# A change to a kernel

A Trainium2 kernel in Tile for eight cores. Each change is traced through the code before it is run; then its result is given, and at the end why.

## The inputs

From the reference program:

~~~python
D_MODEL = 1024
BATCH = 1
SEQ = 512
DEPTH = 2
N_MIXERS = 4
EXPAND = 2
D_INNER = EXPAND * D_MODEL
NORM_EPS = 1e-6
ROPE_THETA = 10000.0
Q_BLOCK = 128
A_HEADS = 16
A_HEAD_DIM = D_INNER // A_HEADS
A_IDX_HEADS = 16
A_IDX_DIM = 64
A_TOPK_MAX = 256
A_SPLITS = (A_HEADS * A_HEAD_DIM, A_HEAD_DIM, A_HEAD_DIM, A_IDX_HEADS * A_IDX_DIM, A_IDX_DIM, A_IDX_HEADS, D_INNER)
B_HEADS = 16
B_HEAD_DIM = D_INNER // B_HEADS
B_CONFIGS = ((128, 1), (512, 4), (2048, 16))
C_HEADS = 8
C_QK_DIM = D_MODEL // C_HEADS
C_V_DIM = D_INNER // C_HEADS
C_CHUNK = 128
C_SPLITS = (C_HEADS * C_QK_DIM, C_HEADS * C_QK_DIM, D_INNER, D_INNER)
D_HEADS = 16
D_K_DIM = D_INNER // D_HEADS
D_V_DIM = D_INNER // D_HEADS
D_CHUNK = 64
kernel_name = "hybrid_dsa_dilated_retnet_hgrn2_trunk"
_drawn_inputs = setup_float32
def setup_float32(seed: int = 0) -> dict:
    key = jax.random.key(0)
    ks = jax.random.split(key, 13)
    a_cols = sum(A_SPLITS)
    c_cols = sum(C_SPLITS)
    na, nb_, nc, nd = (_n_layers_of(m) for m in range(N_MIXERS))
    def w(k, shape, fan_in):
        return jax.random.normal(k, shape, jnp.float32) * (fan_in ** -0.5)
    return {
        "x": jax.random.normal(ks[0], (BATCH, SEQ, D_MODEL), jnp.float32),
        "norm_g": 1.0 + 0.02 * jax.random.normal(ks[1], (DEPTH, D_MODEL), jnp.float32),
        "final_g": 1.0 + 0.02 * jax.random.normal(ks[2], (D_MODEL,), jnp.float32),
        "a_w_in": w(ks[3], (na, D_MODEL, a_cols), D_MODEL),
        "a_w_out": w(ks[4], (na, D_INNER, D_MODEL), D_INNER),
        "b_w_in": w(ks[5], (nb_, D_MODEL, 4 * D_INNER), D_MODEL),
        "b_w_out": w(ks[6], (nb_, D_INNER, D_MODEL), D_INNER),
        "c_w_in": w(ks[7], (nc, D_MODEL, c_cols), D_MODEL),
        "c_w_out": w(ks[8], (nc, D_INNER, D_MODEL), D_INNER),
        "d_w_in": w(ks[9], (nd, D_MODEL, 4 * D_INNER), D_MODEL),
        "d_w_out": w(ks[10], (nd, D_INNER, D_MODEL), D_INNER),
        "hgrn_lb_logits": 0.5 * jax.random.normal(ks[11], (DEPTH, D_INNER), jnp.float32),
    }
def setup_float32(seed=0):
    import zlib
    import numpy as np
    out = dict(_drawn_inputs(seed))
    spreads = {}
    factors = {'norm_g': 4.63, 'final_g': 2.786}
    for name, (base, spread) in spreads.items():
        noise = np.random.default_rng([zlib.crc32(name.encode()), seed]).standard_normal(out[name].shape)
        drawn = base * np.exp(spread * noise) if base else spread * noise
        out[name] = __import__('jax').numpy.asarray(drawn.astype(out[name].dtype))
    for name, factor in factors.items():
        out[name] = (out[name] * factor).astype(out[name].dtype)
    return out
def setup_inputs():
    return {k: jnp.asarray(v).astype(jnp.bfloat16) for k, v in setup_float32(0).items()}
~~~

## The kernel

This version passes the check below. Parts that the changes do not touch are left out, as marked.

~~~python
import numpy as np
import ml_dtypes
import concourse.bass as bass
from concourse import mybir
F32 = mybir.dt.float32
F16 = mybir.dt.float16
BF = mybir.dt.bfloat16
ALU = mybir.AluOpType
ACT = mybir.ActivationFunctionType
AX = mybir.AxisListType
G = [list(range(8))]
NIT = 10
WS = 1024.0
def input_shard_spec():
    return {}
def _tables():
    f = (10000.0 ** (-np.arange(0, 128, 2) / 128.0)).astype(np.float32)
    t = np.arange(512).astype(np.float32)
    ang = (t[:, None] * f[None, :]).astype(np.float32)
    c = np.cos(ang.astype(np.float64)).astype(np.float32)
    s = np.sin(ang.astype(np.float64)).astype(np.float32)
    ci, si = c[:, ::2] / WS, s[:, ::2] / WS
# ... lines 23 to 29 left out
        tt = 8 * i + r
# ... lines 31 to 42 left out
    iqrot = np.zeros((128, 2, 512), np.float32)
    for p in range(128):
        j = p % 32
        iqrot[p, 0] = ci[tn, j]
        iqrot[p, 1] = si[tn, j] if p < 64 else -si[tn, j]
    rot1 = np.zeros((128, 2, 512), np.float16)
    for p in range(128):
        rot1[p, 0] = c[tk, p % 64]
        rot1[p, 1] = s[tk, p % 64]
    b1 = np.zeros((128, 2, 512), np.float16)
# ... lines 53 to 69 left out
def kernel(tc, ins, outs):
    nc = tc.nc
    V, S, P, T, Q = nc.vector, nc.scalar, nc.gpsimd, nc.tensor, nc.sync
    tb = {k: nc.inline_tensor(v, name="tb_" + k) for k, v in _tables().items()}
    pid = Q.partition_id()
    x = ins["x"][0]
    aw = ins["a_w_in"][0].rearrange("(k p) c -> p k c", p=128)
    awo = ins["a_w_out"][0].rearrange("(h p) c -> p h c", p=128)
    bw = ins["b_w_in"][0].rearrange("(k p) (g c) -> p k g c", p=128, g=4)
    bwo = ins["b_w_out"][0].rearrange("(h p) c -> p h c", p=128)
    out = outs[0][0]
    with tc.sbuf_pool(name="sb", bufs=1) as sb, tc.sbuf_pool(name="wk", bufs=2) as wk, \
            tc.psum_pool(name="ps", bufs=6) as ps, tc.psum_pool(name="pacc", bufs=2) as pacc:
        def bank(shape=(128, 512), dt=F32, name="p"):
            return ps.tile(list(shape), dt, tag="p", name=name)
        def abank(shape=(128, 512), dt=F32, name="o"):
            return pacc.tile(list(shape), dt, tag="o", name=name)
        share = {"fa": "wl1", "wqk": "xin", "q1": "wq", "q2": "wz", "sz1": "zz", "sqj": "zz", "hgd0": "iqrot", "hgd1": "th",
                 "sz": "xT", "Sm": "iqa", "below": "iqb", "r1": "iqd", "rz": "iqr", "od0": "wiqh", "od1": "wiql", "fo": "xo",
                 "cs": "qd", "vT1": "qst", "v1": "zd", "htok": "wq", "h2": "zz", "qh10": "kall", "pTa": "xh", "pTb": "wkv",
                 "m0": "wik", "m1": "wikh", "m2": "wikl", "e00": "xoh", "e01": "iqh", "e10": "iql", "e11": "vall",
                 "qh00": "Wh", "qh01": "Wl", "qh11": "kc", "dg10": "Sn", "dg11": "junk", "oz10": "mb", "oz11": "cm",
                 "self_": "wiq", "selb": "wiqp", "qsw": "iqr", "iqp": "wiqh", "qr": "wiql", "oz": "wiq", "b1": "zst"}
        def st(shape, dt, name):
            return sb.tile(list(shape), dt, name=name, tag=share.get(name, name))
        def gate(tile_ap, dep_ap):
            P.tensor_copy(tile_ap, dep_ap)
        idb = st([128, 128], BF, "idb")
        gl = st([16, 128], BF, "gl")
        xo = st([64, 1024], BF, "xo")
        own = st([64, 208], F32, "own")
        xin = st([128, 4, 1024], BF, "xin")
        wkv = st([128, 8, 256], BF, "wkv")
        wik = st([128, 8, 80], BF, "wik")
        wiq = st([128, 8, 128], BF, "wiq")
        iqrot = st([128, 2, 512], F32, "iqrot")
        qrot = st([128, 2, 64], F32, "qrot")
        misc = st([128, 776], BF, "misc")
        cm = st([64, 512], BF, "cm")
        wq = st([128, 8, 256], BF, "wq")
        wz = st([128, 8, 256], BF, "wz")
        Q.dma_start(out=idb[:], in_=tb["ident"][:, :])
        Q.dma_start(out=gl[:], in_=ins["norm_g"][:, :].rearrange("l (k p) -> (l k) p", p=128))
        Q.dma_start(out=xo[:], in_=x.rearrange("(i c) d -> c i d", c=8)[bass.ds(pid, 1), :, :].rearrange("c i d -> (c i) d"))
        xr = x.rearrange("(a p) d -> p a d", p=128)
        Q.dma_start(out=wik[:], in_=aw[:, :, 3328:3408])
        Q.dma_start(out=xin[:, :, 0:512], in_=xr[:, :, 0:512])
        Q.dma_start(out=wiq[:], in_=aw[:, :, bass.ds(pid * 128 + 2304, 128)])
        Q.dma_start(out=xin[:, :, 512:1024], in_=xr[:, :, 512:1024])
        Q.dma_start(out=wkv[:], in_=aw[:, :, 2048:2304])
        Q.dma_start(out=own[:], in_=tb["own"][bass.ds(pid, 1), :, :].rearrange("c i d -> (c i) d"))
        Q.dma_start(out=iqrot[:], in_=tb["iqrot"][:, :, :])
        Q.dma_start(out=misc[:], in_=tb["misc"][:, :])
        Q.dma_start(out=wq[:], in_=aw[:, :, bass.ds(pid * 256, 256)])
        Q.dma_start(out=wz[:], in_=aw[:, :, bass.ds(pid * 256 + 3408, 256)])
        Q.dma_start(out=cm[:], in_=tb["cm"][bass.ds(pid, 1), :, :].rearrange("c i d -> (c i) d"))
        Q.dma_start(out=qrot[:], in_=tb["qrot"][bass.ds(pid, 1), :, :, :].rearrange("c p a i -> (c p) a i"))
        id16 = st([128, 128], F16, "id16")
        idf = st([64, 64], F32, "idf")
        onesb = st([128, 128], BF, "onesb")
        ones16 = st([128, 128], F16, "ones16")
        onesf = st([128, 128], F32, "onesf")
        mhalf = st([128, 1], F32, "mhalf")
        P.memset(onesb[:], 1.0)
        P.memset(onesf[:], 1.0)
        P.memset(ones16[:], 1.0)
        P.memset(mhalf[:], -0.5)
        P.tensor_copy(id16[:], idb[:])
        P.tensor_copy(idf[:], idb[0:64, 0:64])
        pg = bank([128, 16], BF)
        T.transpose(pg[:], gl[:], idb[0:16, 0:16])
        gf = st([128, 2, 8], F32, "gf")
        V.tensor_copy(gf[:].rearrange("p l k -> p (l k)"), pg[:])
        gs = st([128, 8], F32, "gs")
        V.tensor_scalar(gs[:], gf[:, 0, :], WS, None, ALU.mult)
        pxo = bank([128, 8, 64], BF)
        for k in range(8):
            T.transpose(pxo[:, k, :], xo[:, k * 128:(k + 1) * 128], idb[0:64, 0:64])
        xoT = st([128, 8, 64], F16, "xoT")
        S.copy(xoT[:], pxo[:])
        sq = st([64, 1024], F32, "sqj")
        ssq = st([64, 1], F32, "ssq")
        S.activation(sq[:], xo[:], ACT.Square, accum_out=ssq[:])
        xoh = st([128, 8, 64], F16, "xoh")
        V.tensor_tensor(xoh[:], xoT[:], gf[:, 0, :].unsqueeze(2).to_broadcast([128, 8, 64]), ALU.mult)
        def wsplit(w, n, nm):
            wh = st([128, 8, n], F16, nm + "h")
            wl = st([128, 8, n], F16, nm + "l")
            V.tensor_tensor(wh[:], w[:], gs[:].unsqueeze(2).to_broadcast([128, 8, n]), ALU.mult)
            for k in range(8):
                V.scalar_tensor_tensor(wl[:, k, :], w[:, k, :], gs[:, k:k + 1], wh[:, k, :], ALU.mult, ALU.subtract)
            return wh, wl
        wikh, wikl = wsplit(wik, 80, "wik")
        ms = st([64, 1], F32, "ms")
        V.tensor_scalar(ms[:], ssq[:], 1.0 / 1024, 1e-6, ALU.mult, ALU.add)
        rst = st([64, 1], F32, "rst")
        P.tensor_tensor(rst[:], ms[:], mhalf[0:64, :], ALU.pow)
        wiqp = st([128, 8, 128], BF, "wiqp")
        for t in range(2):
            P.tensor_copy(wiqp[:].rearrange("p k (t h j) -> p k t h j", t=2, h=2)[:, :, t, :, :], wiq[:].rearrange("p k (h t j) -> p k t h j", h=2, t=2)[:, :, t, :, :])
        xT = st([128, 8, 8, 64], F16, "xT")
        xh = st([128, 8, 8, 64], F16, "xh")
        def xpose(k):
            px = bank([128, 512], BF)
            for a in range(4):
                T.transpose(px[:, a * 128:(a + 1) * 128], xin[:, a, k * 128:(k + 1) * 128], idb[:])
            S.copy(xT[:, k, :, :], px[:].rearrange("p (i c) -> p c i", c=8))
        for k in range(4):
            xpose(k)
        pk2 = bank([64, 80])
        n = 0
        for k in range(8):
            for w_ in (wikh, wikl):
                T.matmul(pk2[:], xoT[:, k, :], w_[:, k, :], start=(n == 0), stop=(n == 15))
                n += 1
        for k in range(4, 8):
            xpose(k)
        wiqh, wiql = wsplit(wiqp, 128, "wiq")
        pk = bank([64, 256])
        for k in range(8):
            T.matmul(pk[:], xoh[:, k, :], wkv[:, k, :], start=(k == 0), stop=(k == 7))
        piq = bank([128, 512])
        n = 0
        for k in range(8):
            for w_ in (wiqh, wiql):
                T.matmul(piq[:], w_[:, k, :], xT[:, k, :, :], start=(n == 0), stop=(n == 15))
                n += 1
        ro = st([64, 192], F32, "ro")
        V.tensor_scalar(ro[:], own[:, 0:192], rst[:], None, ALU.mult)
        def rope_tok(dst, src, cos, sin, d, nm):
            ta = st([64, 2 * d], F32, nm + "a")
            tb_ = st([64, 2 * d], F32, nm + "b")
            cb = cos.unsqueeze(1).to_broadcast([64, 2, d])
            V.tensor_tensor(ta[:].rearrange("p (t j) -> p t j", t=2), src.rearrange("p (t j) -> p t j", t=2), cb, ALU.mult)
            V.tensor_tensor(tb_[:, 0:d], src[:, d:2 * d], sin, ALU.mult)
            V.tensor_tensor(tb_[:, d:2 * d], src[:, 0:d], sin, ALU.mult)
            V.tensor_tensor(dst[:, 0:d], ta[:, 0:d], tb_[:, 0:d], ALU.subtract)
            V.tensor_tensor(dst[:, d:2 * d], ta[:, d:2 * d], tb_[:, d:2 * d], ALU.add)
# ... lines 208 to 226 left out
        V.tensor_tensor(ta[:], piq[:], iqrot[:, 0, :], ALU.mult)
        V.tensor_tensor(tb2[0:64, :], piq[64:128, :], iqrot[64:128, 1, :], ALU.mult)
        V.tensor_tensor(tb2[64:128, :], piq[0:64, :], iqrot[0:64, 1, :], ALU.mult)
        iqr = st([128, 512], F32, "iqr")
        V.tensor_tensor(iqr[:], ta[:], tb2[:], ALU.add)
        iqh = st([128, 8, 64], F16, "iqh")
        S.copy(iqh[:].rearrange("p c i -> p (c i)"), iqr[:])
        iql = st([128, 8, 64], F16, "iql")
        V.tensor_tensor(iql[:].rearrange("p c i -> p (c i)"), iqr[:], iqh[:].rearrange("p c i -> p (c i)"), ALU.subtract)
        for k in range(8):
            V.tensor_scalar(xh[:, k, :, :], xT[:, k, :, :], gf[:, 0, k:k + 1], None, ALU.mult)
        kall = st([128, 8, 3, 64], F16, "kall")
        vall = st([128, 4, 128], F16, "vall")
        iqd = st([128, 2, 8, 64], F16, "iqd")
        with tc.collective(replica_groups=G, shared_outs=[kall[:], vall[:]], sems=2, stream="e1a") as cc:
            n1 = cc.remote_dma_broadcast_einops(kall[:], kT[:], remote_sem=cc.sems[0], repeat="R p a i -> S p R a i")
            n2 = cc.remote_dma_broadcast_einops(vall[:], vst[:], remote_sem=cc.sems[1], repeat="R (k i) f -> S (R i) k f", sizes=dict(k=4, i=16))
            cc.wait_inc(cc.sems[0], n1, acquire=[kall[:]])
            cc.wait_inc(cc.sems[1], n2, acquire=[vall[:]])
        with tc.collective(replica_groups=G, shared_outs=[iqd[:]], sems=1, stream="e1b") as cc:
            tot = 0
            for hl, src in ((0, iqh), (1, iql)):
                for t in range(2):
                    tot += cc.remote_dma_broadcast_einops(
                        iqd[hl * 64 + t * 32:hl * 64 + t * 32 + 32, :, :, :], src[t * 64:t * 64 + 64, :, :],
                        remote_sem=cc.sems[0], rearrange="R (h j) S i -> S j h R i", sizes=dict(h=2, j=32))
            cc.wait_inc(cc.sems[0], tot, acquire=[iqd[:]])
        qst = st([128, 2, 8, 64], F16, "qst")
        zst = st([128, 2, 8, 64], F16, "zst")
        for w_, dst in ((wq, qst), (wz, zst)):
            for h in range(2):
                pq = bank([128, 512])
                for k in range(8):
                    T.matmul(pq[:], w_[:, k, h * 128:(h + 1) * 128], xh[:, k, :, :], start=(k == 0), stop=(k == 7))
                S.copy(dst[:, h, :, :].rearrange("p c i -> p (c i)"), pq[:])
        qd = st([128, 8, 2, 64], F16, "qd")
        zd = st([128, 8, 2, 64], F16, "zd")
        with tc.collective(replica_groups=G, shared_outs=[qd[:], zd[:]], sems=2, stream="e2") as cc:
            n1 = cc.remote_dma_broadcast_einops(qd[:], qst[:], remote_sem=cc.sems[0], rearrange="R p h S i -> S p R h i")
            n2 = cc.remote_dma_broadcast_einops(zd[:], zst[:], remote_sem=cc.sems[1], rearrange="R p h S i -> S p R h i")
            cc.wait_inc(cc.sems[0], n1, acquire=[qd[:]])
            cc.wait_inc(cc.sems[1], n2, acquire=[zd[:]])
        self_ = st([64, 4, 128], F32, "self_")
        P.tensor_copy(self_[:], misc[0:64, 0:512].rearrange("p (b q) -> p b q", b=4))
        piw = bank([128, 4, 16])
        for b in range(4):
            T.matmul(piw[:, b, :], self_[:, b, :], iwr[:], start=True, stop=True)
        iwm = st([128, 4, 2, 8], F32, "iwm")
        V.tensor_tensor(iwm[:], piw[:].rearrange("p b (r g) -> p b g r", g=2),
                        misc[:, 768:776].unsqueeze(1).unsqueeze(1).to_broadcast([128, 4, 2, 8]), ALU.mult)
        iwp = st([128, 4, 2], F32, "iwp")
        V.tensor_reduce(iwp[:], iwm[:], AX.X, ALU.add)
# ... lines 279 to 295 left out
        selb = st([64, 4, 2, 128], BF, "selb")
        for g in range(2):
            P.tensor_copy(selb[:, :, g, :], misc[0:64, 0:512].rearrange("p (b q) -> p b q", b=4))
        def kslot(tile, a, nb, lo=0, hi=128):
            return tile[lo:hi, :, a, :].rearrange("p r (k i) -> p k r i", k=4)[:, 0:nb, :, :]
        iqp = st([128, 2, 4, 8, 16], F16, "iqp")
# ... lines 302 to 308 left out
        def score(b, g):
            N = 128 * (b + 1)
            pr = bank([128, 512])
            T.matmul(pr[:, 0:N], iqp[:, g, b, :, :], kslot(kall, 1, b + 1), start=True, stop=False)
            T.matmul(pr[:, 0:N], iqp[0:64, g, b, :, :], kslot(kall, 2, b + 1, 0, 64), start=False, stop=True)
            rh = wk.tile([128, 512], F16, tag="rh", name="rh", bufs=3)
            S.activation(rh[:, 0:N], pr[:, 0:N], ACT.Relu)
            rl = wk.tile([128, 512], F16, tag="rl", name="rl", bufs=3)
            V.scalar_tensor_tensor(rl[:, 0:N], pr[:, 0:N], 0.0, rh[:, 0:N], ALU.max, ALU.subtract)
            rel[(b, g)] = (rh, rl)
        def ssum(n, b, g):
            N = 128 * (b + 1)
            rh, rl = rel[(b, g)]
            T.matmul(psc[:, 0:N], Wh[:, b, g, :], rh[:, 0:N], start=(n == 0), stop=False)
            T.matmul(psc[:, 0:N], Wl[:, b, g, :], rh[:, 0:N], start=False, stop=False)
            T.matmul(psc[:, 0:N], Wh[:, b, g, :], rl[:, 0:N], start=False, stop=(n == 7))
        for n in range(10):
            if n < 8:
                score(*tiles[n])
            if n >= 2:
                ssum(n - 2, *tiles[n - 2])
        wo0 = [sb.tile([128, 4, 1024], BF, name="wo0", tag="wo%d" % j) for j in range(4)]
        wl1 = st([128, 8, 4, 256], BF, "wl1")
        rot1 = st([128, 2, 512], F16, "rot1")
        b1 = st([128, 2, 512], F16, "b1")
        gF = st([64, 1024], BF, "gF")
        for j in range(4):
            gate(wo0[j][0:1, 0, 0:1], iqd[0:1, 0, 0, 0:1])
        gate(wl1[0:1, 0, 0, 0:1], qd[0:1, 0, 0, 0:1])
        gate(rot1[0:1, 0, 0:1], qd[0:1, 0, 0, 0:1])
        for j in range(4):
            for e in range(2):
                Q.dma_start(out=wo0[j][:, e * 2:e * 2 + 2, :], in_=awo[:, j * 4 + e * 2:j * 4 + e * 2 + 2, :])
        for k in range(0, 8, 2):
            for e in range(2):
                Q.dma_start(out=wl1[:, k + e, :, :], in_=bw[:, k + e, :, bass.ds(pid * 256, 256)])
        Q.dma_start(out=rot1[:], in_=tb["rot1"][:, :, :])
        Q.dma_start(out=b1[:], in_=tb["b1"][:, :, :])
        Q.dma_start(out=gF[:], in_=ins["final_g"][:].unsqueeze(0).to_broadcast([64, 1024]))
        lo = st([64, 1], F32, "lo")
# ... lines 349 to 384 left out
        qsw = st([128, 16, 64], F16, "qsw")
        S.copy(qsw[0:64, :, :], qf[64:128, :, :])
        S.copy(qsw[64:128, :, :], qf[0:64, :, :])
        q1 = st([128, 16, 64], F32, "q1")
        q2 = st([128, 16, 64], F32, "q2")
        qr = st([128, 4, 2, 8, 16], F16, "qr")
# ... lines 391 to 395 left out
        zz = st([128, 16, 64], F32, "zz")
        P.tensor_tensor(zz[:], zd[:].rearrange("p r h i -> p (r h) i"), rrow[:].unsqueeze(1).to_broadcast([128, 16, 64]), ALU.mult)
        th = st([128, 16, 64], F32, "th")
        S.activation(th[:], zz[:], ACT.Tanh, scale=0.5)
        sz = st([128, 16, 64], F32, "sz")
        P.tensor_tensor(sz[:], zz[:], th[:], ALU.mult)
        P.tensor_tensor(sz[:], sz[:], zz[:], ALU.add)
        oz = st([128, 16, 64], F16, "oz")
        dgs, pes = {}, {}
        def rows0(b):
            N = 128 * (b + 1)
            dgm = wk.tile([128, 2, 128], BF, tag="dgm", name="dgm", bufs=3)
            for g in range(2):
                pS = bank([128, 512])
                T.matmul(pS[:, 0:N], qr[:, b, g, :, :], kc[:, 0:b + 1, :], start=True, stop=False)
                T.matmul(pS[:, 0:N], selb[:, b, g, :], mb[:, 0:N], start=False, stop=True)
                mx = wk.tile([128, 1], F32, tag="mx", name="mx", bufs=4)
                V.tensor_reduce(mx[:], pS[:, 0:N], AX.X, ALU.max, negate=True)
                V.tensor_scalar(dgm[:, g, :], idb[:], mx[:], None, ALU.mult)
            dgs[b] = dgm
        def cols0(b):
            pe = wk.tile([128, 4, 256], F16, tag="pe", name="pe", bufs=3)
            for k0 in range(0, b + 1, 2):
                nk = min(2, b + 1 - k0)
                pt = bank([128, 2, 256])
                for k in range(k0, k0 + nk):
                    o_ = pt[:, k - k0, :]
                    T.matmul(o_, kc[:, k, :], qr[:, b, :, :, :], start=True, stop=False)
                    T.matmul(o_, mb[:, k * 128:(k + 1) * 128], selb[:, b, :, :], start=False, stop=False)
                    T.matmul(o_, onesb[:], dgs[b][:], start=False, stop=True)
                S.activation(pe[:, k0:k0 + nk, :], pt[:, 0:nk, :], ACT.Exp)
            pes[b] = pe
        def pv0(b):
            po = abank([128, 2, 256])
            for k in range(b + 1):
                T.matmul(po[:, 1, :], ones16[:], pes[b][:, k, :], start=(k == 0), stop=(k == b))
            for k in range(b + 1):
                T.matmul(po[:, 0, :], vall[:, k, :], pes[b][:, k, :], start=(k == 0), stop=(k == b))
            rd = wk.tile([128, 256], F32, tag="rd", name="rd", bufs=2)
            V.reciprocal(rd[:], po[:, 1, :])
            tt = wk.tile([128, 256], F32, tag="tt", name="tt", bufs=2)
            V.tensor_tensor(tt[:], po[:, 0, :], rd[:], ALU.mult)
            V.tensor_tensor(oz[:, :, 16 * b:16 * b + 16], tt[:].rearrange("p (h i) -> p h i", i=16), sz[:, :, 16 * b:16 * b + 16], ALU.mult)
        rows0(3)
        rows0(2)
        cols0(3)
# ... lines 442 to 454 left out
        for a in range(2):
# ... lines 456 to 463 left out
            with tc.collective(replica_groups=G, shared_outs=[hgd[a][:]], sems=1, stream="e3%d" % a) as cc:
                n1 = cc.remote_dma_broadcast_einops(hgd[a][:], hg[a][:], remote_sem=cc.sems[0], repeat="R p k i -> S p R k i")
                cc.wait_inc(cc.sems[0], n1, acquire=[hgd[a][:]])
        def rstd_row(sqt, nm):
            pss = bank([64, 1])
            for k in range(8):
                T.matmul(pss[:], sqt[:, k, :], onesb[:, 0:1], start=(k == 0), stop=(k == 7))
            m_ = st([64, 1], F32, nm + "m")
            V.tensor_scalar(m_[:], pss[:], 1.0 / 1024, 1e-6, ALU.mult, ALU.add)
            r_ = st([64, 1], F32, nm + "r")
            P.tensor_tensor(r_[:], m_[:], mhalf[0:64, :], ALU.pow)
            d_ = st([64, 64], F32, nm + "d")
            V.tensor_scalar(d_[:], idf[:], r_[:], None, ALU.mult)
            pr_ = bank([128, 64])
            T.matmul(pr_[:], onesf[0:64, :], d_[:], start=True, stop=True)
            rr = st([128, 64], F32, nm + "rr")
            V.tensor_copy(rr[:], pr_[:])
            return rr
        r1o = rstd_row(hs, "n1")
        r1 = st([128, 8, 64], F32, "r1")
        with tc.collective(replica_groups=G, shared_outs=[r1[:]], sems=1, stream="e3r") as cc:
            n1 = cc.remote_dma_broadcast_einops(r1[:], r1o[:], remote_sem=cc.sems[0], repeat="R p i -> S p R i")
            cc.wait_inc(cc.sems[0], n1, acquire=[r1[:]])
        wqk = st([128, 8, 2, 2, 128], BF, "wqk")
        for g in range(2):
            for t in range(2):
                P.tensor_copy(wqk[:, :, g, t, :].rearrange("p k (h j) -> p k h j", h=2), wl1[:, :, g, :].rearrange("p k (h t j) -> p k t h j", h=2, t=2)[:, :, t, :, :])
        wo1 = [sb.tile([128, 4, 1024], BF, name="wo1", tag="wo%d" % j) for j in range(4)]
        for j in range(4):
            gate(wo1[j][0:1, 0, 0:1], r1[0:1, 0, 0:1])
            for e in range(2):
                Q.dma_start(out=wo1[j][:, e * 2:e * 2 + 2, :], in_=bwo[:, j * 4 + e * 2:j * 4 + e * 2 + 2, :])
        def hm(k):
            return hgd[k // 4][:, :, k % 4, :].rearrange("p r (k i) -> p k r i", k=4)
        r1k = r1[:].rearrange("p r (k i) -> p k r i", k=4)
        cs = st([128, 2, 512], F16, "cs")
        for a in range(2):
            V.tensor_tensor(cs[:, a, :].rearrange("p (k r i) -> p k r i", k=4, r=8), rot1[:, a, :].rearrange("p (k r i) -> p k r i", k=4, r=8), r1k, ALU.mult)
        rz = st([128, 512], F32, "rz")
        P.tensor_copy(rz[:].rearrange("p (k r i) -> p k r i", k=4, r=8), r1k)
        qkh = []
        for g in range(2):
            ab = []
            for t in range(2):
                pq = bank([128, 512])
                for k in range(8):
                    T.matmul(pq[:], wqk[:, k, g, t, :], hm(k), start=(k == 0), stop=(k == 7))
                e = st([128, 512], F16, "e%d%d" % (g, t))
                S.activation(e[:], pq[:], ACT.Copy, scale=(128.0 ** -0.5 if g == 0 else 1.0))
                ab.append(e)
            m = [st([128, 512], F16, "m%d" % j) for j in range(4)]
            V.tensor_tensor(m[0][:], ab[0][:], cs[:, 0, :], ALU.mult)
            V.tensor_tensor(m[1][:], ab[1][:], cs[:, 1, :], ALU.mult)
            V.tensor_tensor(m[2][:], ab[0][:], cs[:, 1, :], ALU.mult)
            V.tensor_tensor(m[3][:], ab[1][:], cs[:, 0, :], ALU.mult)
            hh = []
            for h in range(2):
# ... lines 521 to 531 left out
        v1 = st([128, 4, 256], F16, "v1")
        vT1 = st([128, 2, 512], F16, "vT1")
# ... lines 534 to 547 left out
        sz1 = st([128, 2, 512], F32, "sz1")
        pT1 = [st([128, 4, 512], F16, "pT" + "ab"[h]) for h in range(2)]
        def rows1(h):
            for b in range(4):
                N = 128 * (b + 1)
                pS = bank([128, 512])
                T.matmul(pS[:, 0:N], qh[h][:, b * 128:(b + 1) * 128], kh[h][:, 0:N], start=True, stop=False)
                T.matmul(pS[:, 0:N], id16[:], b1[:, 0, (3 - b) * 128:512], start=False, stop=True)
                mx = wk.tile([128, 1], F32, tag="mx", name="mx", bufs=4)
                V.tensor_reduce(mx[:], pS[:, 0:N], AX.X, ALU.max, negate=True)
                V.tensor_scalar(dg1[h][:, b, :], idb[:], mx[:], None, ALU.mult)
        def zproj(h):
            pz = bank([128, 512])
            for k in range(8):
                T.matmul(pz[:], wl1[:, k, 3, h * 128:(h + 1) * 128], hm(k), start=(k == 0), stop=(k == 7))
            z1 = wk.tile([128, 512], F32, tag="z1", name="z1")
            V.tensor_tensor(z1[:], pz[:], rz[:], ALU.mult)
            t1 = wk.tile([128, 512], F32, tag="t1", name="t1")
            S.activation(t1[:], z1[:], ACT.Tanh, scale=0.5)
            V.scalar_tensor_tensor(sz1[:, h, :], t1[:], 1.0, z1[:], ALU.add, ALU.mult)
        def cols1(h):
            for k in range(4):
                w = 512 - 128 * k
                pt = bank([128, 512])
                T.matmul(pt[:, 0:w], kh[h][:, k * 128:(k + 1) * 128], qh[h][:, k * 128:512], start=True, stop=False)
                T.matmul(pt[:, 0:w], id16[:], b1[:, 1, 0:w], start=False, stop=False)
                T.matmul(pt[:, 0:w], onesb[:], dg1[h][:, k:4, :], start=False, stop=True)
                S.activation(pT1[h][:, k, k * 128:512], pt[:, 0:w], ACT.Exp)
        def pv1(h):
            pD = abank()
            pO = abank()
            for (lhs, acc) in (("d", pD), ("o", pO)):
                for k in range(4):
                    lt = ones16[:] if lhs == "d" else v1[:, k, h * 128:(h + 1) * 128]
                    T.matmul(acc[:, k * 128:512], lt, pT1[h][:, k, k * 128:512], start=(k == 0), stop=(k == 3))
            rd = wk.tile([128, 512], F32, tag="z1", name="rd1")
            V.reciprocal(rd[:], pD[:])
            V.tensor_tensor(rd[:], rd[:], sz1[:, h, :], ALU.mult)
            V.tensor_tensor(oz1[h][:].rearrange("p c (k i) -> p k c i", k=4), pO[:].rearrange("p (k c i) -> p k c i", k=4, c=8),
                            rd[:].rearrange("p (k c i) -> p k c i", k=4, c=8), ALU.mult)
            with tc.collective(replica_groups=G, shared_outs=[od[h][:]], sems=1, stream="e4%d" % h) as cc:
                n1 = cc.remote_dma_broadcast_einops(od[h][:], oz1[h][:], remote_sem=cc.sems[0], rearrange="R p S i -> S p R i")
                cc.wait_inc(cc.sems[0], n1, acquire=[od[h][:]])
        rows1(0)
        zproj(0)
# ... lines 593 to 598 left out
        htok = st([64, 1024], F32, "htok")
# ... lines 600 to 606 left out
        h2 = st([64, 1024], F32, "h2")
        ss2 = st([64, 2], F32, "ss2")
        fo = st([64, 1024], BF, "fo")
        pys = []
        for h in range(2):
            for a in range(2):
# ... lines 613 to 617 left out
                if h == 0:
                    V.tensor_tensor(htok[:, sl], py[:], htok[:, sl], ALU.add)
                else:
                    V.tensor_tensor(h2[:, sl], py[:], htok[:, sl], ALU.add)
                    S.activation(htok[:, sl], h2[:, sl], ACT.Square, accum_out=ss2[:, a:a + 1])
        mf = st([64, 1], F32, "mf")
        V.tensor_tensor(mf[:], ss2[:, 0:1], ss2[:, 1:2], ALU.add)
        V.tensor_scalar(mf[:], mf[:], 1.0 / 1024, 1e-6, ALU.mult, ALU.add)
        r2 = st([64, 1], F32, "r2")
        P.tensor_tensor(r2[:], mf[:], mhalf[0:64, :], ALU.pow)
        V.scalar_tensor_tensor(fo[:], h2[:], r2[:], gF[:], ALU.mult, ALU.mult)
        fa = st([64, 8, 1024], BF, "fa")
        with tc.collective(replica_groups=G, shared_outs=[fa[:]], sems=1, stream="e5") as cc:
            n1 = cc.remote_dma_broadcast_einops(fa[:], fo[:], remote_sem=cc.sems[0], repeat="R p d -> S p R d")
            cc.wait_inc(cc.sems[0], n1, acquire=[fa[:]])
        Q.dma_start(out=out.rearrange("(i c) d -> i c d", c=8), in_=fa[:])
~~~

## The check

Each version is built for the chip and then run in the instruction-level simulator with its race detector on. The run must end, and the outputs must be finite and agree with the reference within bounds. A version can fail by a data race, a semaphore race, a deadlock, NaN or inf, wrong values, a read of memory that it has not written, or a refusal by the build. The simulator fills memory that was never written with NaN and refuses most reads of bytes that still belong to an earlier tile. Tile gives a tile its slot at its first write; tiles of one tag take their slots in the order in which the code first writes them, while other ready work may be reordered; a deadlock over slots is found when the kernel is built.

## Change 1, to the kernel above

~~~diff
--- before.py
+++ after.py
@@ -84,12 +84,12 @@
             return ps.tile(list(shape), dt, tag="p", name=name)
         def abank(shape=(128, 512), dt=F32, name="o"):
             return pacc.tile(list(shape), dt, tag="o", name=name)
-        share = {"fa": "wl1", "wqk": "xin", "q1": "wq", "q2": "wz", "sz1": "zz", "sqj": "zz", "hgd0": "iqrot", "hgd1": "th",
+        share = {"fa0": "xT", "fa1": "xh", "wikf": "sz1x", "wqk": "xin", "q1": "wq", "q2": "wz", "sz1": "zz", "sqj": "zz", "hgd0": "iqrot", "hgd1": "th",
                  "sz": "xT", "Sm": "iqa", "below": "iqb", "r1": "iqd", "rz": "iqr", "od0": "wiqh", "od1": "wiql", "fo": "xo",
-                 "cs": "qd", "vT1": "qst", "v1": "zd", "htok": "wq", "h2": "zz", "qh10": "kall", "pTa": "xh", "pTb": "wkv",
+                 "cs": "qd", "vT1": "qst", "v1": "zd", "htok": "wq", "h2": "zz", "qh10": "kall", "pTa": "xin1", "pTb": "wkv",
                  "m0": "wik", "m1": "wikh", "m2": "wikl", "e00": "xoh", "e01": "iqh", "e10": "iql", "e11": "vall",
                  "qh00": "Wh", "qh01": "Wl", "qh11": "kc", "dg10": "Sn", "dg11": "junk", "oz10": "mb", "oz11": "cm",
-                 "self_": "wiq", "selb": "wiqp", "qsw": "iqr", "iqp": "wiqh", "qr": "wiql", "oz": "wiq", "b1": "zst"}
+                 "self_": "wiq", "qsw": "iqr", "iqp": "wiqh", "qr": "wiql", "oz": "wiq", "b1": "zst"}
         def st(shape, dt, name):
             return sb.tile(list(shape), dt, name=name, tag=share.get(name, name))
         def gate(tile_ap, dep_ap):
@@ -108,13 +108,13 @@
         cm = st([64, 512], BF, "cm")
         wq = st([128, 8, 256], BF, "wq")
         wz = st([128, 8, 256], BF, "wz")
-        Q.dma_start(out=idb[:], in_=tb["ident"][:, :])
-        Q.dma_start(out=gl[:], in_=ins["norm_g"][:, :].rearrange("l (k p) -> (l k) p", p=128))
+        xr = x.rearrange("(a p) d -> p a d", p=128)
+        S.dma_start(out=idb[:], in_=tb["ident"][:, :])
+        S.dma_start(out=gl[:], in_=ins["norm_g"][:, :].rearrange("l (k p) -> (l k) p", p=128))
+        S.dma_start(out=xin[:, :, 0:512], in_=xr[:, :, 0:512])
+        Q.dma_start(out=wiq[:], in_=aw[:, :, bass.ds(pid * 128 + 2304, 128)])
         Q.dma_start(out=xo[:], in_=x.rearrange("(i c) d -> c i d", c=8)[bass.ds(pid, 1), :, :].rearrange("c i d -> (c i) d"))
-        xr = x.rearrange("(a p) d -> p a d", p=128)
         Q.dma_start(out=wik[:], in_=aw[:, :, 3328:3408])
-        Q.dma_start(out=xin[:, :, 0:512], in_=xr[:, :, 0:512])
-        Q.dma_start(out=wiq[:], in_=aw[:, :, bass.ds(pid * 128 + 2304, 128)])
         Q.dma_start(out=xin[:, :, 512:1024], in_=xr[:, :, 512:1024])
         Q.dma_start(out=wkv[:], in_=aw[:, :, 2048:2304])
         Q.dma_start(out=own[:], in_=tb["own"][bass.ds(pid, 1), :, :].rearrange("c i d -> (c i) d"))
@@ -130,43 +130,31 @@
         ones16 = st([128, 128], F16, "ones16")
         onesf = st([128, 128], F32, "onesf")
         mhalf = st([128, 1], F32, "mhalf")
+        wrm = st([128, 512], F16, "wrm")
+        P.memset(ones16[:], 1.0)
+        P.memset(wrm[:], 0.0)
         P.memset(onesb[:], 1.0)
         P.memset(onesf[:], 1.0)
-        P.memset(ones16[:], 1.0)
         P.memset(mhalf[:], -0.5)
         P.tensor_copy(id16[:], idb[:])
         P.tensor_copy(idf[:], idb[0:64, 0:64])
+        def warm(n):
+            pw = bank()
+            for _ in range(n):
+                T.matmul(pw[:], ones16[:], wrm[:], start=True, stop=True)
+        warm(6)
         pg = bank([128, 16], BF)
         T.transpose(pg[:], gl[:], idb[0:16, 0:16])
         gf = st([128, 2, 8], F32, "gf")
         V.tensor_copy(gf[:].rearrange("p l k -> p (l k)"), pg[:])
         gs = st([128, 8], F32, "gs")
         V.tensor_scalar(gs[:], gf[:, 0, :], WS, None, ALU.mult)
-        pxo = bank([128, 8, 64], BF)
-        for k in range(8):
-            T.transpose(pxo[:, k, :], xo[:, k * 128:(k + 1) * 128], idb[0:64, 0:64])
-        xoT = st([128, 8, 64], F16, "xoT")
-        S.copy(xoT[:], pxo[:])
         sq = st([64, 1024], F32, "sqj")
         ssq = st([64, 1], F32, "ssq")
-        S.activation(sq[:], xo[:], ACT.Square, accum_out=ssq[:])
+        ms = st([64, 1], F32, "ms")
+        rst = st([64, 1], F32, "rst")
+        xoT = st([128, 8, 64], F16, "xoT")
         xoh = st([128, 8, 64], F16, "xoh")
-        V.tensor_tensor(xoh[:], xoT[:], gf[:, 0, :].unsqueeze(2).to_broadcast([128, 8, 64]), ALU.mult)
-        def wsplit(w, n, nm):
-            wh = st([128, 8, n], F16, nm + "h")
-            wl = st([128, 8, n], F16, nm + "l")
-            V.tensor_tensor(wh[:], w[:], gs[:].unsqueeze(2).to_broadcast([128, 8, n]), ALU.mult)
-            for k in range(8):
-                V.scalar_tensor_tensor(wl[:, k, :], w[:, k, :], gs[:, k:k + 1], wh[:, k, :], ALU.mult, ALU.subtract)
-            return wh, wl
-        wikh, wikl = wsplit(wik, 80, "wik")
-        ms = st([64, 1], F32, "ms")
-        V.tensor_scalar(ms[:], ssq[:], 1.0 / 1024, 1e-6, ALU.mult, ALU.add)
-        rst = st([64, 1], F32, "rst")
-        P.tensor_tensor(rst[:], ms[:], mhalf[0:64, :], ALU.pow)
-        wiqp = st([128, 8, 128], BF, "wiqp")
-        for t in range(2):
-            P.tensor_copy(wiqp[:].rearrange("p k (t h j) -> p k t h j", t=2, h=2)[:, :, t, :, :], wiq[:].rearrange("p k (h t j) -> p k t h j", h=2, t=2)[:, :, t, :, :])
         xT = st([128, 8, 8, 64], F16, "xT")
         xh = st([128, 8, 8, 64], F16, "xh")
         def xpose(k):
@@ -176,24 +164,50 @@
             S.copy(xT[:, k, :, :], px[:].rearrange("p (i c) -> p c i", c=8))
         for k in range(4):
             xpose(k)
+        wiqh = st([128, 8, 128], F16, "wiqh")
+        wiql = st([128, 8, 128], F16, "wiql")
+        def perm(ap):
+            return ap.rearrange("p (h t j) -> p t h j", h=2, t=2)
+        def plain(ap):
+            return ap.rearrange("p (t h j) -> p t h j", t=2, h=2)
+        for k in range(8):
+            V.tensor_scalar(plain(wiqh[:, k, :]), perm(wiq[:, k, :]), gs[:, k:k + 1], None, ALU.mult)
+            V.scalar_tensor_tensor(plain(wiql[:, k, :]), perm(wiq[:, k, :]), gs[:, k:k + 1], plain(wiqh[:, k, :]), ALU.mult, ALU.subtract)
+        wikf = st([128, 8, 80], F32, "wikf")
+        wikh = st([128, 8, 80], F16, "wikh")
+        wikl = st([128, 8, 80], F16, "wikl")
+        P.tensor_tensor(wikf[:], wik[:], gs[:].unsqueeze(2).to_broadcast([128, 8, 80]), ALU.mult)
+        P.tensor_copy(wikh[:], wikf[:])
+        P.tensor_tensor(wikl[:], wikf[:], wikh[:], ALU.subtract)
+        pxo = bank([128, 8, 64], BF)
+        for k in range(8):
+            T.transpose(pxo[:, k, :], xo[:, k * 128:(k + 1) * 128], idb[0:64, 0:64])
+        S.copy(xoT[:], pxo[:])
+        V.tensor_tensor(xoh[:], xoT[:], gf[:, 0, :].unsqueeze(2).to_broadcast([128, 8, 64]), ALU.mult)
+        piq = abank()
+        def iqmm(k):
+            for j, w_ in enumerate((wiqh, wiql)):
+                T.matmul(piq[:], w_[:, k, :], xT[:, k, :, :], start=(k == 0 and j == 0), stop=(k == 7 and j == 1))
+        for k in range(4, 8):
+            xpose(k)
+        for k in range(4):
+            iqmm(k)
+        S.activation(sq[:], xo[:], ACT.Square, accum_out=ssq[:])
+        V.tensor_scalar(ms[:], ssq[:], 1.0 / 1024, 1e-6, ALU.mult, ALU.add)
+        P.tensor_tensor(rst[:], ms[:], mhalf[0:64, :], ALU.pow)
         pk2 = bank([64, 80])
         n = 0
         for k in range(8):
             for w_ in (wikh, wikl):
                 T.matmul(pk2[:], xoT[:, k, :], w_[:, k, :], start=(n == 0), stop=(n == 15))
                 n += 1
-        for k in range(4, 8):
-            xpose(k)
-        wiqh, wiql = wsplit(wiqp, 128, "wiq")
         pk = bank([64, 256])
         for k in range(8):
             T.matmul(pk[:], xoh[:, k, :], wkv[:, k, :], start=(k == 0), stop=(k == 7))
-        piq = bank([128, 512])
-        n = 0
+        for k in range(4, 8):
+            iqmm(k)
         for k in range(8):
-            for w_ in (wiqh, wiql):
-                T.matmul(piq[:], w_[:, k, :], xT[:, k, :, :], start=(n == 0), stop=(n == 15))
-                n += 1
+            S.activation(xh[:, k, :, :], xT[:, k, :, :], ACT.Copy, scale=gf[:, 0, k:k + 1])
         ro = st([64, 192], F32, "ro")
         V.tensor_scalar(ro[:], own[:, 0:192], rst[:], None, ALU.mult)
         def rope_tok(dst, src, cos, sin, d, nm):
@@ -233,8 +247,6 @@
         S.copy(iqh[:].rearrange("p c i -> p (c i)"), iqr[:])
         iql = st([128, 8, 64], F16, "iql")
         V.tensor_tensor(iql[:].rearrange("p c i -> p (c i)"), iqr[:], iqh[:].rearrange("p c i -> p (c i)"), ALU.subtract)
-        for k in range(8):
-            V.tensor_scalar(xh[:, k, :, :], xT[:, k, :, :], gf[:, 0, k:k + 1], None, ALU.mult)
         kall = st([128, 8, 3, 64], F16, "kall")
         vall = st([128, 4, 128], F16, "vall")
         iqd = st([128, 2, 8, 64], F16, "iqd")
@@ -253,19 +265,18 @@
             cc.wait_inc(cc.sems[0], tot, acquire=[iqd[:]])
         qst = st([128, 2, 8, 64], F16, "qst")
         zst = st([128, 2, 8, 64], F16, "zst")
-        for w_, dst in ((wq, qst), (wz, zst)):
+        qd = st([128, 8, 2, 64], F16, "qd")
+        zd = st([128, 8, 2, 64], F16, "zd")
+        def proj(w_, dst, recv, nm):
             for h in range(2):
                 pq = bank([128, 512])
                 for k in range(8):
                     T.matmul(pq[:], w_[:, k, h * 128:(h + 1) * 128], xh[:, k, :, :], start=(k == 0), stop=(k == 7))
                 S.copy(dst[:, h, :, :].rearrange("p c i -> p (c i)"), pq[:])
-        qd = st([128, 8, 2, 64], F16, "qd")
-        zd = st([128, 8, 2, 64], F16, "zd")
-        with tc.collective(replica_groups=G, shared_outs=[qd[:], zd[:]], sems=2, stream="e2") as cc:
-            n1 = cc.remote_dma_broadcast_einops(qd[:], qst[:], remote_sem=cc.sems[0], rearrange="R p h S i -> S p R h i")
-            n2 = cc.remote_dma_broadcast_einops(zd[:], zst[:], remote_sem=cc.sems[1], rearrange="R p h S i -> S p R h i")
-            cc.wait_inc(cc.sems[0], n1, acquire=[qd[:]])
-            cc.wait_inc(cc.sems[1], n2, acquire=[zd[:]])
+            with tc.collective(replica_groups=G, shared_outs=[recv[:]], sems=1, stream=nm) as cc:
+                n1 = cc.remote_dma_broadcast_einops(recv[:], dst[:], remote_sem=cc.sems[0], rearrange="R p h S i -> S p R h i")
+                cc.wait_inc(cc.sems[0], n1, acquire=[recv[:]])
+        proj(wq, qst, qd, "e2q")
         self_ = st([64, 4, 128], F32, "self_")
         P.tensor_copy(self_[:], misc[0:64, 0:512].rearrange("p (b q) -> p b q", b=4))
         piw = bank([128, 4, 16])
@@ -327,15 +338,19 @@
                 score(*tiles[n])
             if n >= 2:
                 ssum(n - 2, *tiles[n - 2])
+        proj(wz, zst, zd, "e2z")
+        warm(30)
         wo0 = [sb.tile([128, 4, 1024], BF, name="wo0", tag="wo%d" % j) for j in range(4)]
         wl1 = st([128, 8, 4, 256], BF, "wl1")
         rot1 = st([128, 2, 512], F16, "rot1")
         b1 = st([128, 2, 512], F16, "b1")
         gF = st([64, 1024], BF, "gF")
         for j in range(4):
-            gate(wo0[j][0:1, 0, 0:1], iqd[0:1, 0, 0, 0:1])
-        gate(wl1[0:1, 0, 0, 0:1], qd[0:1, 0, 0, 0:1])
-        gate(rot1[0:1, 0, 0:1], qd[0:1, 0, 0, 0:1])
+            for e in range(2):
+                gate(wo0[j][0:1, e * 2, 0:1], qd[0:1, 0, 0, 0:1])
+        for k in range(8):
+            gate(wl1[0:1, k, 0, 0:1], zd[0:1, 0, 0, 0:1])
+        gate(rot1[0:1, 0, 0:1], zd[0:1, 0, 0, 0:1])
         for j in range(4):
             for e in range(2):
                 Q.dma_start(out=wo0[j][:, e * 2:e * 2 + 2, :], in_=awo[:, j * 4 + e * 2:j * 4 + e * 2 + 2, :])
@@ -427,15 +442,21 @@
             pes[b] = pe
         def pv0(b):
             po = abank([128, 2, 256])
-            for k in range(b + 1):
-                T.matmul(po[:, 1, :], ones16[:], pes[b][:, k, :], start=(k == 0), stop=(k == b))
+            pc = bank([128, 2])
+            for g in range(2):
+                for k in range(b + 1):
+                    T.matmul(pc[:, g:g + 1], pes[b][:, k, g * 128:(g + 1) * 128], ones16[:, 0:1], start=(k == 0), stop=(k == b))
             for k in range(b + 1):
                 T.matmul(po[:, 0, :], vall[:, k, :], pes[b][:, k, :], start=(k == 0), stop=(k == b))
-            rd = wk.tile([128, 256], F32, tag="rd", name="rd", bufs=2)
-            V.reciprocal(rd[:], po[:, 1, :])
-            tt = wk.tile([128, 256], F32, tag="tt", name="tt", bufs=2)
-            V.tensor_tensor(tt[:], po[:, 0, :], rd[:], ALU.mult)
-            V.tensor_tensor(oz[:, :, 16 * b:16 * b + 16], tt[:].rearrange("p (h i) -> p h i", i=16), sz[:, :, 16 * b:16 * b + 16], ALU.mult)
+            rd = wk.tile([128, 2], F32, tag="rd", name="rd", bufs=2)
+            V.reciprocal(rd[:], pc[:])
+            dgr = wk.tile([128, 2, 128], F16, tag="dgr", name="dgr", bufs=2)
+            for g in range(2):
+                V.tensor_scalar(dgr[:, g, :], id16[:], rd[:, g:g + 1], None, ALU.mult)
+            T.matmul(po[:, 1, :], ones16[:], dgr[:], start=True, stop=True)
+            sr = wk.tile([128, 256], F32, tag="sr", name="sr", bufs=2)
+            V.tensor_tensor(sr[:].rearrange("p (h i) -> p h i", i=16), po[:, 1, :].rearrange("p (h i) -> p h i", i=16), sz[:, :, 16 * b:16 * b + 16], ALU.mult)
+            V.tensor_tensor(oz[:, :, 16 * b:16 * b + 16], po[:, 0, :].rearrange("p (h i) -> p h i", i=16), sr[:].rearrange("p (h i) -> p h i", i=16), ALU.mult)
         rows0(3)
         rows0(2)
         cols0(3)
@@ -480,6 +501,7 @@
             V.tensor_copy(rr[:], pr_[:])
             return rr
         r1o = rstd_row(hs, "n1")
+        warm(6)
         r1 = st([128, 8, 64], F32, "r1")
         with tc.collective(replica_groups=G, shared_outs=[r1[:]], sems=1, stream="e3r") as cc:
             n1 = cc.remote_dma_broadcast_einops(r1[:], r1o[:], remote_sem=cc.sems[0], repeat="R p i -> S p R i")
@@ -490,8 +512,8 @@
                 P.tensor_copy(wqk[:, :, g, t, :].rearrange("p k (h j) -> p k h j", h=2), wl1[:, :, g, :].rearrange("p k (h t j) -> p k t h j", h=2, t=2)[:, :, t, :, :])
         wo1 = [sb.tile([128, 4, 1024], BF, name="wo1", tag="wo%d" % j) for j in range(4)]
         for j in range(4):
-            gate(wo1[j][0:1, 0, 0:1], r1[0:1, 0, 0:1])
             for e in range(2):
+                gate(wo1[j][0:1, e * 2, 0:1], r1[0:1, 0, 0:1])
                 Q.dma_start(out=wo1[j][:, e * 2:e * 2 + 2, :], in_=bwo[:, j * 4 + e * 2:j * 4 + e * 2 + 2, :])
         def hm(k):
             return hgd[k // 4][:, :, k % 4, :].rearrange("p r (k i) -> p k r i", k=4)
@@ -502,14 +524,17 @@
         rz = st([128, 512], F32, "rz")
         P.tensor_copy(rz[:].rearrange("p (k r i) -> p k r i", k=4, r=8), r1k)
         qkh = []
+        pqk = [[bank() for t in range(2)] for g in range(2)]
+        for a in range(2):
+            for g in range(2):
+                for t in range(2):
+                    for k in range(4 * a, 4 * a + 4):
+                        T.matmul(pqk[g][t][:], wqk[:, k, g, t, :], hm(k), start=(k == 0), stop=(k == 7))
         for g in range(2):
             ab = []
             for t in range(2):
-                pq = bank([128, 512])
-                for k in range(8):
-                    T.matmul(pq[:], wqk[:, k, g, t, :], hm(k), start=(k == 0), stop=(k == 7))
                 e = st([128, 512], F16, "e%d%d" % (g, t))
-                S.activation(e[:], pq[:], ACT.Copy, scale=(128.0 ** -0.5 if g == 0 else 1.0))
+                S.activation(e[:], pqk[g][t][:], ACT.Copy, scale=(128.0 ** -0.5 if g == 0 else 1.0))
                 ab.append(e)
             m = [st([128, 512], F16, "m%d" % j) for j in range(4)]
             V.tensor_tensor(m[0][:], ab[0][:], cs[:, 0, :], ALU.mult)
@@ -564,7 +589,8 @@
             V.tensor_tensor(z1[:], pz[:], rz[:], ALU.mult)
             t1 = wk.tile([128, 512], F32, tag="t1", name="t1")
             S.activation(t1[:], z1[:], ACT.Tanh, scale=0.5)
-            V.scalar_tensor_tensor(sz1[:, h, :], t1[:], 1.0, z1[:], ALU.add, ALU.mult)
+            P.tensor_tensor(t1[:], t1[:], z1[:], ALU.mult)
+            P.tensor_tensor(sz1[:, h, :], t1[:], z1[:], ALU.add)
         def cols1(h):
             for k in range(4):
                 w = 512 - 128 * k
@@ -576,15 +602,21 @@
         def pv1(h):
             pD = abank()
             pO = abank()
-            for (lhs, acc) in (("d", pD), ("o", pO)):
-                for k in range(4):
-                    lt = ones16[:] if lhs == "d" else v1[:, k, h * 128:(h + 1) * 128]
-                    T.matmul(acc[:, k * 128:512], lt, pT1[h][:, k, k * 128:512], start=(k == 0), stop=(k == 3))
-            rd = wk.tile([128, 512], F32, tag="z1", name="rd1")
-            V.reciprocal(rd[:], pD[:])
-            V.tensor_tensor(rd[:], rd[:], sz1[:, h, :], ALU.mult)
+            pc = bank([128, 4])
+            for b in range(4):
+                for k in range(b + 1):
+                    T.matmul(pc[:, b:b + 1], pT1[h][:, k, b * 128:(b + 1) * 128], ones16[:, 0:1], start=(k == 0), stop=(k == b))
+            for k in range(4):
+                T.matmul(pO[:, k * 128:512], v1[:, k, h * 128:(h + 1) * 128], pT1[h][:, k, k * 128:512], start=(k == 0), stop=(k == 3))
+            rd = wk.tile([128, 4], F32, tag="rd1", name="rd1")
+            V.reciprocal(rd[:], pc[:])
+            dgr = wk.tile([128, 4, 128], F16, tag="dgr1", name="dgr1")
+            V.tensor_tensor(dgr[:], id16[:].unsqueeze(1).to_broadcast([128, 4, 128]), rd[:].unsqueeze(2).to_broadcast([128, 4, 128]), ALU.mult)
+            T.matmul(pD[:], ones16[:], dgr[:], start=True, stop=True)
+            sr = wk.tile([128, 512], F32, tag="z1", name="sr1")
+            V.tensor_tensor(sr[:], pD[:], sz1[:, h, :], ALU.mult)
             V.tensor_tensor(oz1[h][:].rearrange("p c (k i) -> p k c i", k=4), pO[:].rearrange("p (k c i) -> p k c i", k=4, c=8),
-                            rd[:].rearrange("p (k c i) -> p k c i", k=4, c=8), ALU.mult)
+                            sr[:].rearrange("p (k c i) -> p k c i", k=4, c=8), ALU.mult)
             with tc.collective(replica_groups=G, shared_outs=[od[h][:]], sems=1, stream="e4%d" % h) as cc:
                 n1 = cc.remote_dma_broadcast_einops(od[h][:], oz1[h][:], remote_sem=cc.sems[0], rearrange="R p S i -> S p R i")
                 cc.wait_inc(cc.sems[0], n1, acquire=[od[h][:]])
@@ -625,9 +657,12 @@
         V.tensor_scalar(mf[:], mf[:], 1.0 / 1024, 1e-6, ALU.mult, ALU.add)
         r2 = st([64, 1], F32, "r2")
         P.tensor_tensor(r2[:], mf[:], mhalf[0:64, :], ALU.pow)
-        V.scalar_tensor_tensor(fo[:], h2[:], r2[:], gF[:], ALU.mult, ALU.mult)
-        fa = st([64, 8, 1024], BF, "fa")
-        with tc.collective(replica_groups=G, shared_outs=[fa[:]], sems=1, stream="e5") as cc:
-            n1 = cc.remote_dma_broadcast_einops(fa[:], fo[:], remote_sem=cc.sems[0], repeat="R p d -> S p R d")
-            cc.wait_inc(cc.sems[0], n1, acquire=[fa[:]])
-        Q.dma_start(out=out.rearrange("(i c) d -> i c d", c=8), in_=fa[:])
+        fa = [st([64, 8, 512], BF, "fa%d" % a) for a in range(2)]
+        for a in range(2):
+            sl = slice(a * 512, (a + 1) * 512)
+            V.scalar_tensor_tensor(fo[:, sl], h2[:, sl], r2[:], gF[:, sl], ALU.mult, ALU.mult)
+            with tc.collective(replica_groups=G, shared_outs=[fa[a][:]], sems=1, stream="e5%d" % a) as cc:
+                n1 = cc.remote_dma_broadcast_einops(fa[a][:], fo[:, sl], remote_sem=cc.sems[0], repeat="R p d -> S p R d")
+                cc.wait_inc(cc.sems[0], n1, acquire=[fa[a][:]])
+        for a in range(2):
+            Q.dma_start(out=out.rearrange("(i c) d -> i c d", c=8)[:, :, a * 512:(a + 1) * 512], in_=fa[a][:])
~~~

### Trace

1. The diff, in order.
- `share`: `fa0`→tag `xT`, `fa1`→`xh`, `wikf`→`sz1x`, `pTa`→`xin1`; `selb` gets its own tag; `fa` goes.
- Loads: `idb`, `gl` and the first half of `xin` go to `S.dma_start`; `wiq` is issued earlier.
- `wrm`, `warm(n)`: dummy matmuls into a "p" bank.
- `wsplit` and `wiqp` go; `wiqh/wiql` are built on V, `wikf/wikh/wikl` on P.
- `xoT`, `sq`, `ms`, `rst` move; `piq` takes tag "o"; `xh` is now made on S.
- e2 splits into `e2q` and `e2z`, the latter after scoring.
- Gates: two per `wo0[j]` on `qd`, eight on `wl1` and one on `rot1`, all on `zd`; `wo1` per half.
- `pv0`, `pv1`: column sums in `pc`, diagonal `dgr`, broadcast matmul.
- `pqk`: four banks at once. `zproj`: the last op splits in two on P.
- The tail: `fo`, `fa` and the output DMA go in halves.

2. Tags. `xT` holds 8*8*64*2 = 8192 B; its users are xT, sz (4096 B), then fa0, [64,8,512] BF = 8192 B. `xh`: xh, then fa1, both 8192 B. Is xh still live when fa1 takes the slot? Its last reader is `proj(wz, ...)`, far earlier, and sz is last read in `pv0`. `selb` needs a slot of 2048 B in place of that of `wiqp`. `zst` is first written in `proj(wz, ...)` and `b1` in a DMA below it, so that tag keeps its order. `wz` is read there before `q2` is written. All close.

3. Space: the additions are xin1 4096, sz1x 2560, wrm 1024, dgr replacing part of rd/tt (about +1024), dgr1 2048 and a few small ones, about 10.5 KiB. The total cannot be formed because lines are left out; the large printed tiles (four `wo` at 8192, `wl1` 16384, xin, xT and xh at 8192 each) stand at about 72 KiB. That leaves room, though no sum proves it.

4. Head loads. `S.dma_start` is legal, since the Trainium skill puts HWDGE on SP and ACT. `xin` is written in two disjoint halves from two queues; `xpose(0..3)` reads columns 0 to 511 and `xpose(4..7)` the rest, and Tile places the waits. Both operands of `warm` are memset in full (`ones16`, `wrm`), so no NaN enters; 6 or 30 matmuls each with start=True rewrite one bank that nobody reads, and the tile is then released.

5. Does the direct split equal the old permuted one? Old: wiqp at (t,h,j) = wiq at (h,t,j). New: `perm(wiq[:, k, :])` gives t,h,j from 128 = 2*2*32 and `plain` writes t,h,j in order. Same mapping, same scalar `gs[:, k:k + 1]`. For wik, P writes wikf = w*gs in F32, then wikh as its F16 rounding, then wikl = wikf - wikh: the old quantities. P touches only SBUF there. All eight k of wikh/wikl exist before pk2 reads them.

6. `piq` in "o": iqmm(0) sets start at j=0; iqmm(7) stops at j=1. Between k=3 and k=4 the pk2 and pk groups run. Would their start flags clear bits of piq? The skill's PSUM page limits the clear to the bank × quadrants written, and pk2 and pk sit in other banks. Accumulation holds. The second "o" slot remains free meanwhile.

7. `S.activation(xh..., ACT.Copy, scale=gf[:, 0, k:k + 1])`: gf is [128,2,8] F32, so the scale is [128,1] in SBUF. The ScalarE tables page says a scale may be an immediate or a per-partition SBUF pointer whichever table is read; Copy gets separate operand handling in the compiler back end, with no refusal named there. xT is complete for each k. The value is the old product.

8. e2 split: qd has one semaphore in `e2q`, zd one in `e2z`, each waited with its own count. Could the P gates on zd stall its senders? zst is filled by PE and S from wz and xh, written before those gates in the code, and every core runs the same order. The gates write `wl1[0:1,k,0,0:1]` at k=0..7, each [1,1]; the DMA for each k then overwrites that element, ordered as a write after a write. Both `wo0` halves follow the same pattern. Closed.

9. `pv0`, b=3: for g=0, k=0..3 accumulates into pc[:,0]; g=1's start clears the bits of the bank but not its data, and column 0 is complete by then. pc is [query,1] because lhsT is pes[b][:,k,g*128:+128] and rhs ones16[:,0:1]; `rstd_row` shows the same one-column form. dgr[p,g,j] = δ(p,j)*rd[p,g], so ones16.T @ dgr gives rd at column g*128+j in all rows, the layout of po[:,0,:]. po[:,1,:] is started only after po[:,0,:] has finished in program order. sr and oz each take one PSUM input, as VectorE requires. b=0: one k with start and stop both true; also right.

10. F16 for the reciprocal: each sum holds exp(s - max) near 1 for the maximum and at most some hundreds of terms, so rd lies roughly in 0.002 to 1, normal in F16 with error near 2^-11. That is small beside the bf16 output. Top-k selection is made earlier and is not affected.

11. `pv1`: pc[:,b] reads pT1[h][:,k,b*128:+128] for k≤b; cols1 writes k*128:512, so b=0 reads only k=0 and b=3 all four, never an unwritten part. dgr [128,4,128] is one F16 bank-wide operand of 512 columns. The tile() order is pD, pO while the first writes are pO, pD: with two slots, does h=1 stall? pO of h=1 waits for a slot freed by V's sr or oz1 of h=0, neither of which needs h=1. No cycle. In "z1", the order z1, z1, sr1 matches the old rd1.

12. `pqk` holds 4 of 6 "p" banks, k 0..3 in each and then 4..7, start only at k=0. Interleaved groups in different banks keep their bits. Banks wanted by the code before it (`rstd_row`, `warm(6)`) come first; the readers free all four.

13. `zproj`: t1*z1 + z1 = (t1+1)*z1, on SBUF, legal for P. Tail: fo[:,0:512] is sent while V writes the disjoint half; r2 exists before both. fa[a] is [64,8,512], and the output slice [:, :, a*512:+512] matches, so every column is stored.

14. The riskiest new access is `po[:, 1, :]` written into the bank of the live accumulator; it closes because all `po[:, 0, :]` matmuls precede it on PE and first_mm leaves data intact. The pointer scale on Copy and the unseen lines remain as minor build risks. The forecast is a pass.

Verdict before the run: it passes the check (chance of passing: 82 in 100).

### Result

The version was refused by the build.

~~~text
AssertionError: scalar_tensor_tensor: in0 lowers to [[1024, 128], [32, 2], [64, 2], [1, 32]], which has 3 free dimensions of more than one element; the compiler back end takes at most two besides the partition dimension (contiguous dimensions merge: slice or rearrange the operand so that they do, or issue one scalar_tensor_tensor per outer index) (the compiler back end: "ScalarTensorTensor instruction requires 2D or 3D inputs")
~~~

## Trying a fix

The build refuses in0 of `V.scalar_tensor_tensor(plain(wiql[:, k, :]), perm(wiq[:, k, :]), ...)`. A row of `wiq` has 8*128 = 1024 elements, hence [1024, 128]. `perm` turns 128 = h2 * t2 * j32 into t, h, j with steps 32, 64 and 1: [32, 2], [64, 2], [1, 32]. Neither neighbouring pair merges, so three free dimensions remain and the message allows two. The change set this off by reading the permuted view directly instead of the contiguous `wiqp`. The `tensor_scalar` above it reads the same view and the build passed it. A repair must give in0 at most two free dimensions and keep the split direct: one instruction per t leaves [64, 2], [1, 32]. The other printed `scalar_tensor_tensor` calls, for `rl` and `fo`, have one free dimension.

~~~diff
--- before.py
+++ after.py
@@ -173,5 +173,6 @@
         for k in range(8):
             V.tensor_scalar(plain(wiqh[:, k, :]), perm(wiq[:, k, :]), gs[:, k:k + 1], None, ALU.mult)
-            V.scalar_tensor_tensor(plain(wiql[:, k, :]), perm(wiq[:, k, :]), gs[:, k:k + 1], plain(wiqh[:, k, :]), ALU.mult, ALU.subtract)
+            for t in range(2):
+                V.scalar_tensor_tensor(plain(wiql[:, k, :])[:, t, :, :], perm(wiq[:, k, :])[:, t, :, :], gs[:, k:k + 1], plain(wiqh[:, k, :])[:, t, :, :], ALU.mult, ALU.subtract)
         wikf = st([128, 8, 80], F32, "wikf")
         wikh = st([128, 8, 80], F16, "wikh")
~~~

Each t covers 64 contiguous elements of `wiql` and `wiqh`, and in0 has two free dimensions, so the refusal goes. The two halves fill all 128 columns with the same values, at a cost of eight more instructions and no space. What remains is what the first refusal may have hidden: the pointer scale on the Copy activation, the space total, or the order of slots in left-out lines. No printed line shows such a fault. Chance of passing: 77 in 100.

The patched version passed the check.

The run confirms the cause: with one instruction per `t` the build accepts the split, and the check passes, though the patched version was not run on a chip. The patch cures the fault for the check and adds no order beyond what the split needs. It keeps the direct read of `wiq` and gives up only the single `scalar_tensor_tensor` per `k`. The pointer scale, the space and the slots raised no fault in the check.

## Why change 1 failed

The rule that decides comes from the build message: an input of `scalar_tensor_tensor` may have at most two free dimensions of more than one element after contiguous ones merge, and two merge only when the outer step equals the inner step times the inner count. Before the change, `wsplit` met it with slices such as `w[:, k, :]`, because `P.tensor_copy` had already put the columns in order in `wiqp`.

On a chip. The build refuses this version, so no program exists and nothing reaches a chip.

The trace in hindsight. Step 5 had the right lines and asked only whether the values agree: "Same mapping, same scalar". It wrote the shape, "t,h,j from 128 = 2*2*32", but never the steps, and never asked whether `scalar_tensor_tensor` accepts such a pattern. The operand's legality was assumed.

The removed code was a hint: it permuted with `P.tensor_copy`, one t at a time, and gave `scalar_tensor_tensor` only plain slices. Writing out the steps would have shown that nothing merges; the limit of two itself is known from the message.

Step 11 leaves the wait of `pD` at h=1 without a check of its own. It waits for a slot that the readers of h=0 free, so no fault follows. Step 3 miscounts: in `pv0` the two buffers of `rd` shrink from 1024 B to 8 B each and `sr` takes the size of `tt`, so with 1024 B for the two buffers of `dgr` the change there is about -1 KiB, not "about +1024". The additions listed come to about 8.5 KiB, which only leaves more room. Step 14 named the pointer scale on `Copy` as a build risk; the patched version keeps that line and passes.

To carry over. When a change feeds a rearranged view straight into `scalar_tensor_tensor`, write out each input's step and count pairs, merge what is contiguous, and check that at most two free dimensions of more than one element remain.
